# A change to a kernel

A Trainium2 kernel in Tile for eight cores. Each change is traced through the code before it is run; then its result is given, and at the end why.

## The inputs

From the reference program:

~~~python
D_MODEL = 1024
BATCH = 1
SEQ = 512
DEPTH = 1
GRID_W = 64
CTX_LEN = 256
ATTN_HEADS = 4
ATTN_QK_DIM = 64
ATTN_V_DIM = 2 * ATTN_QK_DIM
ATTN_WIDTH = ATTN_HEADS * ATTN_V_DIM
QKV_WIDTH = 3 * ATTN_WIDTH
AXIS_DIM = ATTN_QK_DIM // 2
ROPE_THETA = 10000.0
Q_BLOCK = 128
POOL_WIDTH = D_MODEL - ATTN_WIDTH
POOL_WINDOWS = (2, 4, 8, 16)
N_POOL_GROUPS = len(POOL_WINDOWS)
POOL_GROUP = POOL_WIDTH // N_POOL_GROUPS
IN_WIDTH = QKV_WIDTH + POOL_WIDTH
N_EXPERTS = 64
TOP_K = 8
N_GROUPS = 8
TOPK_GROUPS = 4
EXPERT_DIM = 256
SHARED_DIM = 256
ROUTED_SCALE = 2.5
EXPERT_BLOCK = 256
EPS = 1e-6
kernel_name = "hybrid_diffattn_pool_moe_dit_layer"
_drawn_inputs = setup_float32
def setup_float32(seed: int = 0) -> dict:
    key = jax.random.key(0)
    ks = jax.random.split(key, 32)
    f32 = jnp.float32
    L, D, E, F, FS = DEPTH, D_MODEL, N_EXPERTS, EXPERT_DIM, SHARED_DIM
    def nrm(k, shape, scale=1.0):
        return jax.random.normal(k, shape, f32) * scale
    def gain(k, shape, s=0.05):
        return 1.0 + s * jax.random.normal(k, shape, f32)
    return {
        "x": nrm(ks[0], (BATCH, SEQ, D)),
        "c": nrm(ks[1], (BATCH, D)),
        "ctx": nrm(ks[2], (BATCH, CTX_LEN, D)),
        "c_ctx": nrm(ks[3], (D,)),
        "w_ada": nrm(ks[4], (L, D, 6 * D), D ** -0.5),
        "b_ada": nrm(ks[5], (L, 6 * D), 0.01),
        "g_pre_mix": gain(ks[6], (L, D)),
        "g_post_mix": gain(ks[7], (L, D)),
        "g_pre_ffn": gain(ks[8], (L, D)),
        "g_post_ffn": gain(ks[9], (L, D)),
        "w_in": nrm(ks[10], (L, D, IN_WIDTH), D ** -0.5),
        "lambda_q1": nrm(ks[11], (L, ATTN_QK_DIM), 0.1),
        "lambda_k1": nrm(ks[12], (L, ATTN_QK_DIM), 0.1),
        "lambda_q2": nrm(ks[13], (L, ATTN_QK_DIM), 0.1),
        "lambda_k2": nrm(ks[14], (L, ATTN_QK_DIM), 0.1),
        "g_subln": gain(ks[15], (L, ATTN_V_DIM)),
        "w_pool": nrm(ks[16], (L, N_POOL_GROUPS, POOL_GROUP, POOL_GROUP), POOL_GROUP ** -0.5),
        "b_pool": nrm(ks[17], (L, POOL_WIDTH), 0.01),
        "pool_scale": gain(ks[18], (L, POOL_WIDTH), 0.1),
        "w_out": nrm(ks[19], (L, D, D), D ** -0.5),
        "w_router": nrm(ks[20], (L, D, E), D ** -0.5),
        "router_bias": nrm(ks[21], (L, E), 0.01),
        "w_e_gate": nrm(ks[22], (L, E, D, F), D ** -0.5),
        "w_e_up": nrm(ks[23], (L, E, D, F), D ** -0.5),
        "w_e_down": nrm(ks[24], (L, E, F, D), F ** -0.5),
        "w_sh_gate": nrm(ks[25], (L, D, FS), D ** -0.5),
        "w_sh_up": nrm(ks[26], (L, D, FS), D ** -0.5),
        "w_sh_down": nrm(ks[27], (L, FS, D), FS ** -0.5),
    }
def setup_float32(seed=0):
    import zlib
    import numpy as np
    out = dict(_drawn_inputs(seed))
    spreads = {}
    factors = {}
    for name, (base, spread) in spreads.items():
        noise = np.random.default_rng([zlib.crc32(name.encode()), seed]).standard_normal(out[name].shape)
        drawn = base * np.exp(spread * noise) if base else spread * noise
        out[name] = __import__('jax').numpy.asarray(drawn.astype(out[name].dtype))
    for name, factor in factors.items():
        out[name] = (out[name] * factor).astype(out[name].dtype)
    return out
def setup_inputs():
    return {k: jnp.asarray(v).astype(jnp.bfloat16) for k, v in setup_float32(0).items()}
~~~

## The kernel

This version passes the check below.

~~~python
import numpy as np
import concourse.bass as bass
import concourse.tile as tile
from concourse import mybir
BF = mybir.dt.bfloat16
F16 = mybir.dt.float16
F32 = mybir.dt.float32
I32 = mybir.dt.int32
U32 = mybir.dt.uint32
ET = mybir.EngineType
ALU = mybir.AluOpType
ACTF = mybir.ActivationFunctionType
AX = mybir.AxisListType
GROUPS = [list(range(8))]
EPS = 1e-6
def input_shard_spec():
    allax = ("core_a", "core_b", "hbm")
    return {
        "w_ada": (None, None, allax),
        "w_pool": (None, ("core_a", "core_b"), "hbm", None),
        "b_pool": (None, ("core_a", "core_b")),
        "pool_scale": (None, ("core_a", "core_b")),
    }
def _rope_table():
    ch = np.arange(64)
    axis, j = ch // 32, ch % 16
    freqs = 10000.0 ** (-np.arange(0, 32, 2, dtype=np.float32) / 32.0)
    t = np.arange(512)
    pos = np.where(axis[:, None] == 0, (t // 64)[None, :], (t % 64)[None, :]).astype(np.float32)
    ang = pos * freqs[j][:, None]
    sign = np.where((ch % 32) < 16, -1.0, 1.0)[:, None]
    return np.concatenate([np.cos(ang), sign * np.sin(ang)], 0).astype(np.float16)
def _bands():
    t = np.arange(512)
    out = []
    for w in (2, 4, 8, 16):
        lo = np.clip(t - w // 2, 0, 512)
        hi = np.clip(t + (w - w // 2), 0, 512)
        m = ((t[None] >= lo[:, None]) & (t[None] < hi[:, None])) / (hi - lo)[:, None] - np.eye(512)
        out.append(m.T)
    m = np.stack(out).reshape(4, 4, 128, 4, 128)
    blocks = [m[:, 0, :, 0], m[:, 1, :, 1], m[:, 3, :, 3], m[:, 0, :, 1], m[:, 1, :, 0]]
    return np.stack(blocks, 2).astype(np.float16)
def _consts():
    p = np.arange(128)
    tri = (p[:, None] < p[None, :]).astype(np.float32)
    iota1 = np.tile(np.arange(128, dtype=np.float32), (128, 1))
    c32 = np.zeros((128, 16), np.float32)
    c32[:, 0] = p
    for t in range(4):
        c32[:, 1 + t] = t * 128 + p - 512
    c32[:, 5:10] = np.array([0, 128, 256, 384, 512], np.float32)
    for q in range(2):
        c32[:, 10 + q] = 2.5 * ((p // 64) == q)
    eye = np.zeros((128, 112), np.float32)
    eye[p, 48 + p % 16] = 1.0
    pair = ((p[:, None] % 64) == (p[None, :] % 64)).astype(np.float32)
    return np.concatenate([tri, iota1, eye], 1).astype(np.float16), c32, pair
def kernel(tc, ins, outs):
    nc = tc.nc
    x, ctx = ins["x"][0], ins["ctx"][0]
    V, S, T, P = nc.vector, nc.scalar, nc.tensor, nc.gpsimd
    rope_d = nc.inline_tensor(_rope_table(), name="ropetab")
    band_d = nc.inline_tensor(_bands(), name="bandtab")
    id_d = nc.inline_tensor(np.eye(128, dtype=np.float16), name="ident16c")
    c16n, c32n, pairn = _consts()
    c16_d = nc.inline_tensor(c16n, name="c16tab")
    c32_d = nc.inline_tensor(c32n, name="c32tab")
    pair_d = nc.inline_tensor(pairn, name="pairtab")
    hxr_d = nc.dram_tensor("hxr_rows", [640, 1024], BF)
    acc_d = nc.dram_tensor("acc_rows", [640, 1024], BF)
    pid = nc.sync.partition_id()
    with tc.sbuf_pool(name="main", bufs=1) as sb, tc.psum_pool(name="psA", bufs=4) as pa, tc.psum_pool(name="psB", bufs=2) as pb:
        def st(shape, dt, name):
            return sb.tile(shape, dt, name=name)
        p1_cm = tc.sbuf_pool(name="ph1", bufs=1)
        p1 = p1_cm.__enter__()
        def st1(shape, dt, name):
            return p1.tile(shape, dt, name=name)
        def rsqrt(out_ap, in_ap, n, nm):
            l = sb.tile(list(out_ap.shape), F32, name="ln" + nm)
            S.activation(out=l[:], in_=in_ap, func=ACTF.Ln, scale=1.0 / n, bias=epsb[0:out_ap.shape[0], :])
            S.activation(out=out_ap, in_=l[:], func=ACTF.Exp, scale=-0.5)
        def mm_ps(shape=(128, 512), dt=F32, name="mm"):
            return pa.tile(list(shape), dt, name=name, tag="mm")
        order = tc.manual_schedule()
        order.__enter__()
        def after(dma, producer):
            tc.add_manual_dep(dma.ins, producer.ins.name, mybir.DependencyInfo(mybir.DependencyClass.Sync, mybir.DependencyReason.DATA), reason="load kept off the DMA rings until then")
        def warm(n, rhs):
            w_ps = mm_ps((128, 512), F32, "warm")
            for _ in range(n):
                T.matmul(w_ps[:], rhs[:, 0:128], rhs, start=True, stop=True)
        S.preload_act_table_set("natural_log_exp_and_others")
        cst = st([16, 128], BF, "cst")
        nc.sync.dma_start(out=cst[0:8, :], in_=ins["c"][0].rearrange("(k p) -> k p", p=128))
        nc.sync.dma_start(out=cst[8:16, :], in_=ins["c_ctx"].rearrange("(k p) -> k p", p=128))
        id16 = st([128, 128], F16, "id16")
        nc.sync.dma_start(out=id16[:], in_=id_d[:, :])
        xt = st1([128, 6, 1024], BF, "xt")
        def load_x(t):
            nc.sync.dma_start(out=xt[:, 2 * t:2 * t + 2, :], in_=x[t * 256:(t + 1) * 256, :].rearrange("(t p) d -> p t d", p=128))
        load_x(0)
        wada = st1([128, 8, 768], BF, "wada")
        wa = ins["w_ada"][0].rearrange("(k p) c -> p k c", p=128)
        for hh in range(4):
            nc.sync.dma_start(out=wada[:, 2 * hh:2 * hh + 2, :], in_=wa[:, 2 * hh:2 * hh + 2, :])
        load_x(1)
        nc.sync.dma_start(out=xt[:, 4:6, :], in_=ctx[:, :].rearrange("(t p) d -> p t d", p=128))
        vst = st1([83, 128], BF, "vst")
        P.dma_start(out=vst[0:48, :], in_=ins["b_ada"][0].rearrange("(k p) -> k p", p=128))
        for n_, nm in enumerate(("g_pre_mix", "g_post_mix", "g_pre_ffn", "g_post_ffn")):
            P.dma_start(out=vst[48 + 8 * n_:56 + 8 * n_, :], in_=ins[nm][0].rearrange("(k p) -> k p", p=128))
        P.dma_start(out=vst[80:81, :], in_=ins["g_subln"][:, :])
        P.dma_start(out=vst[81:82, :], in_=ins["b_pool"][:, :])
        P.dma_start(out=vst[82:83, :], in_=ins["pool_scale"][:, :])
        epsb = st([128, 1], F32, "epsb")
        V.memset(epsb[:], EPS)
        onec = st([128, 1], F32, "onec")
        V.memset(onec[:], 1.0)
        ones_b = st([128, 128], BF, "ones_b")
        V.memset(ones_b[:], 1.0)
        ones_h = st([128, 128], F16, "ones_h")
        V.memset(ones_h[:], 1.0)
        onesf = st([1, 128], F32, "onesf")
        V.memset(onesf[:], 1.0)
        kT = st1([65, 768], F16, "kT")
        V.memset(kT[64:65, :], 1.0)
        M = st([128, 5, 8], F16, "M")
        V.memset(M[:, 4, :], 0.0)
        zt = sb.tile([128, 512], BF, name="zt", tag="hxo")
        V.memset(zt[:], 0.0)
        idb = st([128, 128], BF, "idb")
        V.tensor_copy(out=idb[:], in_=id16[:])
        psc = mm_ps([128, 16], BF)
        T.transpose(psc[:], cst[:], idb[0:16, 0:16])
        ce = st([128, 16], F32, "ce")
        S.activation(out=ce[:], in_=psc[:], func=ACTF.Exp, scale=-1.0)
        V.tensor_scalar(out=ce[:], in0=ce[:], scalar1=1.0, scalar2=None, op0=ALU.add)
        V.reciprocal(out=ce[:], in_=ce[:])
        cs = st([128, 8, 2], F16, "cs")
        V.tensor_tensor(out=cs[:].rearrange("p k v -> p v k"), in0=psc[:].rearrange("p (v k) -> p v k", v=2), in1=ce[:].rearrange("p (v k) -> p v k", v=2), op=ALU.mult)
        ss = st([128, 6], F32, "ss")
        junk = st1([128, 1024], BF, "junk")
        junk2 = st1([128, 1024], BF, "junk2")
        rs = st([128, 6], F32, "rs")
        xn = xt[:].bitcast(F16)
        px = [pb.tile([128, 4, 512], F16, name=f"px{i}", tag="s2") for i in range(2)]
        def norm_pair(t):
            S.activation(out=junk[:], in_=xt[:, t, :], func=ACTF.Square, accum_out=ss[:, t:t + 1])
            V.scalar_tensor_tensor(out=junk2[:], in0=xt[:, t + 1, :], scalar=1.0, in1=xt[:, t + 1, :], op0=ALU.mult, op1=ALU.mult, accum_out=ss[:, t + 1:t + 2])
            if t < 4:
                rsqrt(rs[:, t:t + 2], ss[:, t:t + 2], 1024, f"x{t}")
        def norm_scale(t):
            V.tensor_scalar(out=xn[:, t, :], in0=xt[:, t, :], scalar1=rs[:, t:t + 1], scalar2=None, op0=ALU.mult)
        def x_transposes(t):
            for u in (t, t + 1):
                for k in range(8):
                    T.transpose(px[k // 4][:, k % 4, u * 128:(u + 1) * 128], xn[:, u, k * 128:(k + 1) * 128], id16[:])
        norm_pair(0)
        norm_scale(0)
        norm_scale(1)
        psm = [mm_ps([128, 6, 2], name=f"psm{i}") for i in range(2)]
        for i, ks in enumerate((range(6), range(6, 8))):
            for b in range(6):
                for k in ks:
                    T.matmul(psm[i][:, b, :], wada[:, k, b * 128:(b + 1) * 128], cs[:, k, :], start=(k == ks[0]), stop=(k == ks[-1]))
        mymod = st([128, 12], F32, "mymod")
        V.tensor_copy(out=mymod[:], in_=psm[0][:].rearrange("p b v -> p (b v)"))
        my_i = V.tensor_tensor(out=mymod[:], in0=mymod[:], in1=psm[1][:].rearrange("p b v -> p (b v)"), op=ALU.add)
        x_transposes(0)
        warm(3, xn[:, 0, 0:512])
        allmod = st([128, 8, 12], F32, "allmod")
        with tc.collective(replica_groups=GROUPS, shared_outs=[allmod[:]], sems=1) as cc:
            inc = cc.remote_dma_broadcast_einops(allmod[:], mymod[:], remote_sem=cc.sems[0], repeat="R p f -> S p R f")
            cc.wait_inc(cc.sems[0], inc, acquire=[allmod[:]])
        norm_pair(2)
        norm_scale(2)
        norm_scale(3)
        psv = mm_ps([128, 83], BF)
        T.transpose(psv[:], vst[:], idb[0:83, 0:83])
        vT = st([128, 83], F32, "vT")
        V.tensor_copy(out=vT[:], in_=psv[:])
        x_transposes(2)
        mT = st([128, 48, 2], F32, "mT")
        mT_i = V.tensor_tensor(out=mT[:], in0=allmod[:].rearrange("p r (b v) -> p (r b) v", v=2), in1=vT[:, 0:48].unsqueeze(2).to_broadcast([128, 48, 2]), op=ALU.add)
        gpre, gpost, gpref, gpostf = (vT[:, 48 + 8 * n_:56 + 8 * n_] for n_ in range(4))
        Amix = st([128, 8, 2], F32, "Amix")
        V.scalar_tensor_tensor(out=Amix[:], in0=mT[:, 8:16, :], scalar=1.0, in1=gpre.unsqueeze(2).to_broadcast([128, 8, 2]), op0=ALU.add, op1=ALU.mult)
        norm_pair(4)
        hT = st1([128, 8, 768], F16, "hT")
        warm(3, xn[:, 0, 0:512])
        for k in (4, 0, 5, 1, 6, 2, 3, 7):
            if 4 <= k < 7:
                S.activation(out=hT[:, k, 0:512], in_=px[k // 4][:, k % 4, :], func=ACTF.Identity, scale=Amix[:, k, 0:1], bias=mT[:, k, 0:1])
            else:
                V.tensor_scalar(out=hT[:, k, 0:512], in0=px[k // 4][:, k % 4, :], scalar1=Amix[:, k, 0:1], scalar2=mT[:, k, 0:1], op0=ALU.mult, op1=ALU.add)
        rsqrt(rs[:, 4:6], ss[:, 4:6], 1024, "x4")
        norm_scale(4)
        norm_scale(5)
        win = ins["w_in"][0].rearrange("(k p) c -> p k c", p=128)
        wq = st1([128, 8, 128], BF, "wq")
        wk = st1([128, 8, 128], BF, "wk")
        wvp = st1([128, 8, 192], BF, "wvp")
        ld = nc.sync.dma_start(out=wq[:, :, 0:64], in_=win[:, :, bass.ds(pid * 64, 64)])
        after(ld, my_i)
        nc.sync.dma_start(out=wk[:, :, 0:64], in_=win[:, :, bass.ds(pid * 64 + 512, 64)])
        rope = st1([128, 512], F16, "rope")
        nc.sync.dma_start(out=rope[:], in_=rope_d[:, :])
        nc.sync.dma_start(out=wvp[:, :, 0:128], in_=win[:, :, bass.ds((pid // 2) * 128 + 1024, 128)])
        nc.sync.dma_start(out=wvp[:, :, 128:192], in_=win[:, :, bass.ds(pid * 64 + 1536, 64)])
        band = st1([128, 5, 128], F16, "band")
        nc.sync.dma_start(out=band[:], in_=band_d[bass.ds(pid // 2, 1), :, :].rearrange("o p b n -> p (o b) n"))
        wpl = st1([64, 128], BF, "wpl")
        nc.sync.dma_start(out=wpl[:], in_=ins["w_pool"][0, 0])
        xo_b = st([64, 1024], BF, "xo_b")
        nc.sync.dma_start(out=xo_b[:], in_=x[bass.ds(pid * 64, 64), :])
        lamv = st([1, 4, 64], BF, "lamv")
        wout = sb.tile([128, 8, 1024], BF, name="wout", tag="big")
        wov = ins["w_out"][0].rearrange("(k p) c -> p k c", p=128)
        for hh in range(4):
            nc.sync.dma_start(out=wout[:, 2 * hh:2 * hh + 2, :], in_=wov[:, 2 * hh:2 * hh + 2, :])
        wr = st([128, 8, 64], BF, "wr")
        rb = st([128, 64], BF, "rb")
        c16 = st([128, 368], F16, "c16")
        c32 = st([128, 16], F32, "c32")
        par = st([128, 1], F32, "par")
        nc.sync.dma_start(out=par[:], in_=c32_d[:, bass.ds(pid % 2 + 10, 1)])
        pairm = st([128, 128], F32, "pairm")
        wsgu = sb.tile([128, 2, 8, 256], BF, name="wsgu", tag="sgu")
        wsg, wsu = wsgu[:, 0], wsgu[:, 1]
        wsd = st([128, 2, 1024], BF, "wsd")
        nc.sync.dma_start(out=wsg, in_=ins["w_sh_gate"][0].rearrange("(k p) c -> p k c", p=128))
        nc.sync.dma_start(out=wsu, in_=ins["w_sh_up"][0].rearrange("(k p) c -> p k c", p=128))
        nc.sync.dma_start(out=wsd[:], in_=ins["w_sh_down"][0].rearrange("(k p) c -> p k c", p=128))
        weg, weu, wed = {}, {}, {}
        def alloc_expert(e, alloc):
            weg[e] = alloc([128, 8, 256], BF, f"weg{e}")
            weu[e] = alloc([128, 8, 256], BF, f"weu{e}")
            wed[e] = alloc([128, 2, 1024], BF, f"wed{e}")
        def load_part(e, i, producer=None):
            dst, nm = ((weg, "w_e_gate"), (weu, "w_e_up"), (wed, "w_e_down"))[i]
            i_ = nc.sync.dma_start(out=dst[e][:], in_=ins[nm][0][bass.ds(pid + 8 * e, 1)].rearrange("o (k p) c -> p (o k) c", p=128))
            if producer is not None:
                after(i_, producer)
        def load_expert(e, producer=None):
            for i in range(3):
                load_part(e, i, producer if i == 0 else None)
        for e in range(5):
            alloc_expert(e, st)
        load_expert(0)
        for d_, t0, n_ in ((hxr_d, 512, 2), (acc_d, 0, 4), (acc_d, 256, 6)):
            nc.sync.dma_start(out=d_[t0:t0 + n_ * 64, :].rearrange("(p a) (b c) -> p (a b) c", p=128, c=512) if n_ != 2 else d_[512:640, :].rearrange("p (b c) -> p b c", c=512), in_=zt[:].unsqueeze(1).to_broadcast([128, n_, 512]))
        for w_ in (wq, wk):
            src = w_[:, :, 0:64].rearrange("p k (a h c) -> p k a h c", a=2, h=2)
            dst = w_[:, :, 64:128].rearrange("p k (a h c) -> p k a h c", a=2, h=2)
            for h_ in range(2):
                P.tensor_copy(out=dst[:, :, :, h_, :], in_=src[:, :, :, 1 - h_, :])
        for n_, nm in enumerate(("lambda_q1", "lambda_k1", "lambda_q2", "lambda_k2")):
            P.dma_start(out=lamv[:, n_, :], in_=ins[nm][:, :])
        P.dma_start(out=rb[:], in_=ins["router_bias"][0:1, :].to_broadcast([128, 64]))
        P.dma_start(out=c16[:], in_=c16_d[:, :])
        P.dma_start(out=c32[:], in_=c32_d[:, :])
        P.dma_start(out=pairm[:], in_=pair_d[:, :])
        P.dma_start(out=wr[:], in_=ins["w_router"][0].rearrange("(k p) c -> p k c", p=128))
        qT = st1([65, 512], F16, "qT")
        def proj(w_):
            ps = mm_ps()
            for n_, k in enumerate((4, 0, 5, 1, 6, 2, 3, 7)):
                T.matmul(ps[:], w_[:, k, :], hT[:, k, 0:512], start=(n_ == 0), stop=(n_ == 7))
            return ps
        def rope_apply(ps, o_):
            tmp = p1.tile([128, 512], F16, name="ropetmp", tag="ropetmp", bufs=2)
            V.tensor_tensor(out=tmp[:], in0=ps[:], in1=rope[:], op=ALU.mult)
            V.tensor_tensor(out=o_[0:64, 0:512], in0=tmp[0:64, :], in1=tmp[64:128, :], op=ALU.add)
        psq_ = proj(wq)
        pc = [mm_ps([128, 4, 256], F16, name=f"pc{i}") for i in range(2)]
        for k in range(8):
            for u in (4, 5):
                T.transpose(pc[k // 4][:, k % 4, (u - 4) * 128:(u - 3) * 128], xn[:, u, k * 128:(k + 1) * 128], id16[:])
        rope_apply(psq_, qT)
        psk_ = proj(wk)
        for k in (4, 0, 5, 1, 6, 2, 7, 3):
            if k >= 4:
                V.tensor_scalar(out=hT[:, k, 512:768], in0=pc[k // 4][:, k % 4, :], scalar1=Amix[:, k, 1:2], scalar2=mT[:, k, 1:2], op0=ALU.mult, op1=ALU.add)
            else:
                S.activation(out=hT[:, k, 512:768], in_=pc[k // 4][:, k % 4, :], func=ACTF.Identity, scale=Amix[:, k, 1:2], bias=mT[:, k, 1:2])
        rope_apply(psk_, kT)
        v16 = st1([128, 6, 128], F16, "v16")
        p16 = st1([128, 4, 64], F16, "p16")
        def vproj(j):
            n_ = 192 if j < 4 else 128
            ps = mm_ps([128, 192])
            for k in range(8):
                T.matmul(ps[:, 0:n_], hT[:, k, j * 128:(j + 1) * 128], wvp[:, k, 0:n_], start=(k == 0), stop=(k == 7))
            S.copy(out=v16[:, j, :], in_=ps[:, 0:128])
            if j < 4:
                S.copy(out=p16[:, j, :], in_=ps[:, 128:192])
        negm = st([128, 4], F32, "negm")
        dg = st1([128, 4, 128], F16, "dg")
        def rowmax_mm(t):
            ps = pb.tile([128, 1024], F32, name="s2", tag="s2")
            T.matmul(ps[:, 0:512], qT[0:64, t * 128:(t + 1) * 128], kT[0:64, 0:512], start=True, stop=True)
            T.matmul(ps[:, 512:768], qT[0:64, t * 128:(t + 1) * 128], kT[0:64, 512:768], start=True, stop=True)
            return ps
        def rowmax_red(t, ps):
            V.tensor_reduce(out=negm[:, t:t + 1], in_=ps[:, 0:768], axis=AX.X, op=ALU.max, negate=True)
            if t < 3:
                S.activation(out=dg[:, t, :], in_=id16[:], func=ACTF.Copy, scale=negm[:, t:t + 1])
            else:
                V.tensor_scalar(out=dg[:, t, :], in0=id16[:], scalar1=negm[:, t:t + 1], scalar2=None, op0=ALU.mult)
        psk2 = mm_ps([64, 256])
        for n_, k in enumerate((4, 0, 5, 1, 6, 2, 7, 3)):
            T.matmul(psk2[:], wk[:, k, 0:64], hT[:, k, 512:768], start=(n_ == 0), stop=(n_ == 7))
        S.copy(out=kT[0:64, 512:768], in_=psk2[:])
        def max_row(t0, t1):
            psr = mm_ps()
            w_ = slice(t0 * 128, t1 * 128)
            T.matmul(psr[64:65, w_], ones_h[:, 0:1], dg[:, t0:t1, :].rearrange("p t q -> p (t q)"), start=True, stop=True)
            S.copy(out=qT[64:65, w_], in_=psr[64:65, w_])
        m0 = rowmax_mm(0)
        m1 = rowmax_mm(1)
        rowmax_red(0, m0)
        rowmax_red(1, m1)
        vproj(0)
        m2 = rowmax_mm(2)
        rowmax_red(2, m2)
        vproj(1)
        m3 = rowmax_mm(3)
        max_row(0, 2)
        rowmax_red(3, m3)
        vproj(2)
        max_row(2, 4)
        pT = st1([128, 6, 512], F16, "pT")
        pz = st1([128, 512], F16, "pz")
        def sT(jj):
            ps = pb.tile([128, 2, 512], F32, name="sT", tag="s2")
            for j in (2 * jj, 2 * jj + 1):
                T.matmul(ps[:, j % 2, :], kT[:, j * 128:(j + 1) * 128], qT[:], start=True, stop=True)
            S.activation(out=pT[:, 2 * jj:2 * jj + 2, :], in_=ps[:], func=ACTF.Exp, scale=0.125)
        def pv(jj):
            for j in (2 * jj, 2 * jj + 1):
                T.matmul(psO[:], v16[:, j, :], pT[:, j, :], start=(j == 0), stop=(j == 5))
                if j == 1:
                    V.tensor_tensor(out=pz[:], in0=pT[:, 0, :], in1=pT[:, 1, :], op=ALU.add)
                elif 1 < j < 4:
                    V.tensor_tensor(out=pz[:], in0=pz[:], in1=pT[:, j, :], op=ALU.add)
        send = st1([128, 8, 128], F16, "send")
        pbias = st([128, 1], F32, "pbias")
        V.scalar_tensor_tensor(out=pbias[:], in0=vT[:, 81:82], scalar=0.5, in1=vT[:, 82:83], op0=ALU.mult, op1=ALU.mult)
        sT(0)
        sT(1)
        vproj(3)
        psD = mm_ps([64, 512])
        for b in range(4):
            bl = [(b - 1, 3)] * (b > 0) + [(b, 0 if b == 0 else 2 if b == 3 else 1)] + [(b + 1, 4)] * (b < 3)
            for n_, (t, i) in enumerate(bl):
                T.matmul(psD[:, b * 128:(b + 1) * 128], p16[:, t, :], band[:, i, :], start=(n_ == 0), stop=(n_ == len(bl) - 1))
        dT = st1([64, 512], F16, "dT")
        V.tensor_copy(out=dT[:], in_=psD[:])
        sT(2)
        vproj(4)
        psO = mm_ps()
        pv(0)
        psY = mm_ps()
        T.matmul(psY[:], wpl[:], dT[:], start=True, stop=True)
        V.tensor_scalar(out=send[:, :, 64:128], in0=psY[:].rearrange("p (s t) -> p s t", s=8), scalar1=vT[:, 82:83], scalar2=pbias[:], op0=ALU.mult, op1=ALU.add)
        vproj(5)
        pv(1)
        psZ = mm_ps()
        T.matmul(psZ[:], ones_h[:], pz[:], start=True, stop=False)
        for j in (4, 5):
            T.matmul(psZ[:], ones_h[:], pT[:, j, :], start=False, stop=(j == 5))
        pv(2)
        zr = st1([128, 512], F32, "zr")
        lt = st([1, 2, 64], F32, "lt")
        lv = lamv[:].rearrange("o (a b) d -> o a b d", b=2)
        V.tensor_tensor(out=lt[:], in0=lv[:, :, 0, :], in1=lv[:, :, 1, :], op=ALU.mult)
        ls = st([1, 2], F32, "ls")
        V.tensor_reduce(out=ls[:], in_=lt[:], axis=AX.X, op=ALU.add)
        for h_ in range(2):
            cs_ = slice(h_ * 256, (h_ + 1) * 256)
            S.activation(out=zr[:, cs_], in_=psZ[:, cs_], func=ACTF.Ln)
            S.activation(out=zr[:, cs_], in_=zr[:, cs_], func=ACTF.Exp, scale=-1.0)
            send_i = V.tensor_tensor(out=send[:, 4 * h_:4 * h_ + 4, 0:64], in0=psO[:, cs_].rearrange("p (s t) -> p s t", s=4), in1=zr[:, cs_].rearrange("p (s t) -> p s t", s=4), op=ALU.mult)
        le = st([1, 2], F32, "le")
        S.activation(out=le[:], in_=ls[:], func=ACTF.Exp)
        ll = st([1, 1], F32, "ll")
        V.scalar_tensor_tensor(out=ll[:], in0=le[:, 1:2], scalar=-0.2, in1=le[:, 0:1], op0=ALU.add, op1=ALU.subtract)
        recv = st([128, 8, 128], F16, "recv")
        with tc.collective(replica_groups=GROUPS, shared_outs=[recv[:]], sems=1) as cc:
            inc = cc.remote_dma_broadcast_einops(recv[:], send[:], remote_sem=cc.sems[0], rearrange="R p S f -> S p R f")
            cc.wait_inc(cc.sems[0], inc, acquire=[recv[:]])
        load_expert(1, send_i)
        load_expert(2)
        load_expert(3)
        load_part(4, 0)
        psl = mm_ps([128, 1])
        T.matmul(psl[:], onesf[:], ll[:], start=True, stop=True)
        nlam = st([128, 1], F32, "nlam")
        V.tensor_copy(out=nlam[:], in_=psl[:])
        xo = st([128, 8, 64], BF, "xo")
        psx = mm_ps([128, 8, 64], BF)
        for k in range(8):
            T.transpose(psx[:, k, :], xo_b[:, k * 128:(k + 1) * 128], idb[0:64, 0:64])
        V.tensor_copy(out=xo[:], in_=psx[:])
        ga32 = st([128, 8], F32, "ga32")
        V.scalar_tensor_tensor(out=ga32[:], in0=mT[:, 16:24, 0], scalar=1.0, in1=gpost, op0=ALU.mult, op1=ALU.mult)
        gf32 = st([128, 8], F32, "gf32")
        V.scalar_tensor_tensor(out=gf32[:], in0=mT[:, 40:48, 0], scalar=1.0, in1=gpostf, op0=ALU.mult, op1=ALU.mult)
        Af = st([128, 8], F32, "Af")
        V.scalar_tensor_tensor(out=Af[:], in0=mT[:, 32:40, 0], scalar=1.0, in1=gpref, op0=ALU.add, op1=ALU.mult)
        gsub = st([128, 1], F32, "gsub")
        V.tensor_scalar(out=gsub[:], in0=vT[:, 80:81], scalar1=0.8, scalar2=None, op0=ALU.mult)
        dgf = sb.tile([128, 8, 128], F16, name="dgf", tag="tf", bufs=2)
        idf = st([128, 128], F32, "idf")
        V.tensor_copy(out=idf[:], in_=id16[:])
        for k in range(8):
            V.tensor_scalar(out=dgf[:, k, :], in0=id16[:], scalar1=gf32[:, k:k + 1], scalar2=None, op0=ALU.mult)
        psgf = mm_ps([128, 512], name="gfr")
        for h_ in range(2):
            T.matmul(psgf[h_ * 64:(h_ + 1) * 64, :], ones_h[:, 0:64], dgf[:, h_ * 4:(h_ + 1) * 4, :].rearrange("p k d -> p (k d)"), start=True, stop=True)
        gfr = st([128, 512], F32, "gfr")
        S.copy(out=gfr[:], in_=psgf[:])
        warm(3, pT[:, 0, :])
        p1_cm.__exit__(None, None, None)
        p2_cm = tc.sbuf_pool(name="ph2", bufs=1)
        p2 = p2_cm.__enter__()
        def st2(shape, dt, name):
            return p2.tile(shape, dt, name=name)
        for e in range(5, 8):
            alloc_expert(e, st2)
        GU = [pb.tile([128, 2, 512], F32, name=f"GU{f}", tag="s2") for f in range(2)]
        Hc = [p2.tile([128, 2, 512], F16, name=f"Hc{i}") for i in range(2)]
        for f in range(2):
            S.activation(out=GU[f][:].rearrange("p a n -> p (a n)"), in_=onec[:].to_broadcast([128, 1024]), func=ACTF.Copy, scale=0.0)
        rv = recv[:].rearrange("p (h i) f -> p h i f", i=2)
        a = st([128, 4, 64], F32, "a")
        a_i = V.scalar_tensor_tensor(out=a[:], in0=rv[:, :, 1, 0:64], scalar=nlam[:], in1=rv[:, :, 0, 0:64], op0=ALU.mult, op1=ALU.add)
        asq = st([128, 4, 64], BF, "asq")
        V.tensor_tensor(out=asq[:], in0=a[:], in1=a[:], op=ALU.mult)
        aT = st([128, 8, 64], F16, "aT")
        V.tensor_tensor(out=aT[:, 4:8, :], in0=rv[:, :, 0, 64:128], in1=rv[:, :, 1, 64:128], op=ALU.add)
        psa = mm_ps([128, 256])
        T.matmul(psa[:], ones_b[:], asq[:].rearrange("p h t -> p (h t)"), start=True, stop=True)
        ra = st([128, 256], F32, "ra")
        rsqrt(ra[:], psa[:], 128, "a")
        psy = mm_ps([128, 8, 64])
        for d in range(8):
            for k in range(4, 8):
                T.matmul(psy[:, d, :], wout[:, k, d * 128:(d + 1) * 128], aT[:, k, :], start=(d == 0 and k == 4), stop=False)
        V.scalar_tensor_tensor(out=aT[:, 0:4, :], in0=a[:], scalar=gsub[:], in1=ra[:].rearrange("p (h t) -> p h t", h=4), op0=ALU.mult, op1=ALU.mult)
        for d in range(8):
            for k in range(4):
                T.matmul(psy[:, d, :], wout[:, k, d * 128:(d + 1) * 128], aT[:, k, :], start=False, stop=(d == 7 and k == 3))
        def bcd(v):
            return v[:].unsqueeze(2).to_broadcast([128, 8, 64])
        def bct(v):
            return v[:].unsqueeze(1).to_broadcast([128, 8, 64])
        def rms(src_ap, nm):
            sq = sb.tile([128, 8, 64], BF, name="sq" + nm, tag="sq")
            S.activation(out=sq[:], in_=src_ap, func=ACTF.Square)
            psn = mm_ps([128, 64])
            for k in range(8):
                T.matmul(psn[:], ones_b[:], sq[:, k, :], start=(k == 0), stop=(k == 7))
            r = st([128, 64], F32, "r" + nm)
            rsqrt(r[:], psn[:], 1024, nm)
            return r
        r1 = rms(psy[:], "1")
        t1 = sb.tile([128, 8, 64], F32, name="t1", tag="tf", bufs=2)
        V.tensor_tensor(out=t1[:], in0=psy[:], in1=bcd(ga32), op=ALU.mult)
        x1 = st([128, 8, 64], F32, "x1")
        V.tensor_tensor(out=t1[:], in0=t1[:], in1=bct(r1), op=ALU.mult)
        V.tensor_tensor(out=x1[:], in0=t1[:], in1=xo[:], op=ALU.add)
        r2 = rms(x1[:], "2")
        t2 = sb.tile([128, 8, 64], F32, name="t2", tag="tf", bufs=2)
        V.tensor_tensor(out=t2[:], in0=x1[:], in1=bcd(Af), op=ALU.mult)
        V.tensor_tensor(out=t2[:], in0=t2[:], in1=bct(r2), op=ALU.mult)
        hx = st([128, 8, 64], F16, "hx")
        V.tensor_tensor(out=hx[:], in0=t2[:], in1=mT[:, 24:32, 0:1].to_broadcast([128, 8, 64]), op=ALU.add)
        psr2 = mm_ps([128, 64])
        for k in range(8):
            for h_ in range(2):
                T.matmul(psr2[h_ * 64:(h_ + 1) * 64, :], hx[:, k, :], wr[:, k, :], start=(k == 0), stop=(k == 7))
        psh = mm_ps([128, 512], F16)
        for k in range(8):
            T.transpose(psh[(k // 4) * 64:(k // 4) * 64 + 64, (k % 4) * 128:(k % 4) * 128 + 128], hx[:, k, :], id16[:])
        hxrow = sb.tile([128, 512], BF, name="hxrow", tag="hxo")
        V.tensor_copy(out=hxrow[:], in_=psh[:])
        with tc.collective(replica_groups=GROUPS, shared_outs=[hxr_d[0:512, :]], sems=1) as cc:
            inc = 0
            for h_ in range(2):
                inc += cc.remote_dma_broadcast_einops(hxr_d[0:512, h_ * 512:(h_ + 1) * 512], hxrow[h_ * 64:(h_ + 1) * 64, :], remote_sem=cc.sems[0], repeat="R p d -> S (R p) d")
            cc.wait_inc(cc.sems[0], inc, acquire=[hxr_d[0:512, :]])
        psg = mm_ps([128, 4, 64], name="shp")
        for a_, w_ in enumerate((wsg, wsu)):
            for f in range(2):
                for k in range(8):
                    T.matmul(psg[:, a_ * 2 + f, :], w_[:, k, f * 128:(f + 1) * 128], hx[:, k, :], start=(k == 0), stop=(k == 7))
        ex = st([128, 64], F32, "ex")
        S.activation(out=ex[:], in_=psr2[:], func=ACTF.Exp, scale=-1.0)
        sc = st([128, 64], F32, "sc")
        S.activation(out=ex[:], in_=ex[:], func=ACTF.Ln, bias=onec[:])
        S.activation(out=sc[:], in_=ex[:], func=ACTF.Exp, scale=-1.0)
        bi = st([128, 64], F32, "bi")
        V.tensor_tensor(out=bi[:], in0=sc[:], in1=rb[:], op=ALU.add)
        g8 = st([128, 8, 8], F32, "g8")
        for g in range(8):
            V.max(out=g8[:, g, :], in_=bi[:, g * 8:(g + 1) * 8])
        gs = st([128, 8], F32, "gs")
        V.tensor_tensor(out=gs[:], in0=g8[:, :, 0], in1=g8[:, :, 1], op=ALU.add)
        gt = st([128, 8], F32, "gt")
        V.max(out=gt[:], in_=gs[:])
        pen = st([128, 8], F32, "pen")
        V.tensor_scalar(out=pen[:], in0=gs[:], scalar1=gt[:, 3:4], scalar2=-1e30, op0=ALU.is_lt, op1=ALU.mult)
        mb = st([128, 8, 8], F32, "mb")
        V.tensor_tensor(out=mb[:], in0=bi[:].rearrange("p (g e) -> p g e", g=8), in1=pen[:].unsqueeze(2).to_broadcast([128, 8, 8]), op=ALU.add)
        et = st([128, 8], F32, "et")
        V.max(out=et[:], in_=mb[:].rearrange("p g e -> p (g e)"))
        gw = st([128, 64], F32, "gw")
        wsum = st([128, 1], F32, "wsum")
        V.scalar_tensor_tensor(out=gw[:], in0=mb[:].rearrange("p g e -> p (g e)"), scalar=et[:, 7:8], in1=sc[:], op0=ALU.is_ge, op1=ALU.mult, accum_out=wsum[:])
        wrec = st([128, 1], F32, "wrec")
        V.reciprocal(out=wrec[:], in_=wsum[:])
        G = st([128, 8, 8], F16, "G")
        G_i = V.tensor_scalar(out=G[:].rearrange("p s e -> p e s"), in0=gw[:].rearrange("p (e s) -> p e s", e=8), scalar1=wrec[:], scalar2=par[:], op0=ALU.mult, op1=ALU.mult)
        Gr = st([128, 8, 8], F16, "Gr")
        with tc.collective(replica_groups=GROUPS, shared_outs=[Gr[:]], sems=1) as cc:
            inc = cc.remote_dma_broadcast_einops(Gr[:], G[:], remote_sem=cc.sems[0], rearrange="R p S f -> S p R f")
            cc.wait_inc(cc.sems[0], inc, acquire=[Gr[:]])
        hsh = st([128, 2, 64], F16, "hsh")
        sgs = st([128, 2, 64], F32, "sgs")
        S.activation(out=sgs[:], in_=psg[:, 0:2, :], func=ACTF.Silu)
        V.tensor_tensor(out=hsh[:], in0=psg[:, 2:4, :], in1=sgs[:], op=ALU.mult)
        psx1 = mm_ps([128, 512], name="x1r")
        for k in range(8):
            T.transpose(psx1[(k // 4) * 64:(k // 4) * 64 + 64, (k % 4) * 128:(k % 4) * 128 + 128], x1[:, k, :], idf[:])
        x1r = st([128, 512], F32, "x1r")
        x1r_i = V.tensor_copy(out=x1r[:], in_=psx1[:])
        load_part(4, 1, x1r_i)
        load_part(4, 2)
        load_part(5, 0)
        Gp = Gr[:].rearrange("p (t i) e -> p t i e", i=2)
        Gt = st([128, 4, 8], F32, "Gt")
        Gt_i = V.tensor_tensor(out=Gt[:], in0=Gp[:, :, 0, :], in1=Gp[:, :, 1, :], op=ALU.add)
        Mt = st([128, 4, 8], F16, "Mt")
        V.tensor_scalar(out=M[:, 0:4, :], in0=Gt[:], scalar1=0.0, scalar2=None, op0=ALU.is_gt)
        V.tensor_tensor(out=Mt[:], in0=M[:, 0:4, :], in1=c32[:, 1:5].unsqueeze(2).to_broadcast([128, 4, 8]), op=ALU.mult)
        psp = mm_ps([128, 5, 8], name="psp")
        T.matmul(psp[:].rearrange("p t e -> p (t e)"), c16[:, 0:128], M[:].rearrange("p t e -> p (t e)"), start=True, stop=False)
        for t in range(4):
            T.matmul(psp[:, t + 1:5, :], ones_h[:], M[:, t:t + 1, :].to_broadcast([128, 4 - t, 8]), start=False, stop=(t == 3))
        s0 = st([128, 4, 8], F32, "s0")
        pi = st([128, 4, 8], I32, "pi")
        V.tensor_copy(out=pi[:], in_=psp[:, 0:4, :])
        V.tensor_scalar(out=pi[:], in0=pi[:], scalar1=127, scalar2=None, op0=ALU.bitwise_and)
        V.tensor_copy(out=s0[:], in_=pi[:])
        cni = st([1, 8], I32, "cni")
        V.tensor_scalar(out=cni[:], in0=psp[0:1, 4, :], scalar1=1.0, scalar2=None, op0=ALU.max)
        def counts(*engines):
            return nc.values_load_multi_w_load_instructions(cni[0:1, :], engines=list(engines), min_val=0, max_val=512, skip_runtime_bounds_check_because="a count of 512 tokens, clamped to at least 1")[1]
        Sel = p2.tile([128, 8, 4, 128], F16, name="Sel", tag="XT", bufs=2)
        psV = mm_ps([128, 8, 8], name="psV")
        idx = st([128, 8, 4], U32, "idx")
        wS = st([128, 8, 4], F32, "wS")
        isz = st([128, 8, 4], F32, "isz")
        BW = st([128, 4, 8, 2, 4], F16, "BW")
        def sel(e):
            for t in range(4):
                V.tensor_scalar(out=Sel[:, e, t, :], in0=c16[:, 128:256], scalar1=s0[:, t, e:e + 1], scalar2=None, op0=ALU.is_equal)
        def slots(e):
            for t in range(4):
                T.matmul(psV[:, e, :], Sel[:, e, t, :], BW[:, t, e].rearrange("p a b -> p (a b)"), start=(t == 0), stop=(t == 3))
        def index(e0, e1):
            es = slice(e0, e1)
            V.tensor_scalar(out=isz[:, es], in0=psV[:, es, 0:4], scalar1=0.0, scalar2=c32[:, 0:1], op0=ALU.is_equal, op1=ALU.mult)
            V.scalar_tensor_tensor(out=idx[:, es], in0=psV[:, es, 0:4], scalar=512.0, in1=isz[:, es], op0=ALU.add, op1=ALU.add)
            return V.tensor_copy(out=wS[:, es], in_=psV[:, es, 4:8])
        sel(0)
        p0 = st([128, 4, 8], F32, "p0")
        V.tensor_tensor(out=p0[:], in0=psp[:, 0:4, :], in1=s0[:], op=ALU.subtract)
        J4 = st([128, 32, 4], F16, "J4")
        V.tensor_tensor(out=J4[:], in0=p0[:].rearrange("p t e -> p (t e)").unsqueeze(2).to_broadcast([128, 32, 4]), in1=c32[:, 5:9].unsqueeze(1).to_broadcast([128, 32, 4]), op=ALU.is_equal)
        BWv = BW[:].rearrange("p t e a j -> p (t e) a j")
        V.tensor_tensor(out=BWv[:, :, 0, :], in0=J4[:], in1=Mt[:].rearrange("p t e -> p (t e)").unsqueeze(2).to_broadcast([128, 32, 4]), op=ALU.mult)
        V.tensor_tensor(out=BWv[:, :, 1, :], in0=J4[:], in1=Gt[:].rearrange("p t e -> p (t e)").unsqueeze(2).to_broadcast([128, 32, 4]), op=ALU.mult)
        def gather(dst, e, j):
            P.indirect_dma_start(dst, None, hxr_d[:, :], bass.IndirectOffsetOnAxis(ap=idx[:, e, j:j + 1], axis=0))
        sgt = [sb.tile([128, 512], F32, name=f"sgc{f}", tag="tf", bufs=2) for f in range(2)]
        for f in range(2):
            P.memset(sgt[f][:], 0.0)
        Xg, XTt = {}, {}
        XgB = sb.tile([128, 4, 1024], BF, name="XgB", tag="sgu")
        def nest(n_, fn, then=None):
            with tc.If(n_ > 128) as arm:
                fn(1)
                if then is not None:
                    then()
                with tc.If(n_ > 256):
                    fn(2)
                    with tc.If(n_ > 384):
                        fn(3)
            if then is not None:
                with arm.Else():
                    then()
        def stage_g(e):
            for j in range(2):
                Xg[e, j] = p2.tile([128, 1024], BF, name=f"Xg{e}_{j}", tag="Xg", bufs=8)
                Xg[e, 2 + j] = XgB[:, e % 3 if j == 0 else 3, :]
            gather(Xg[e, 0][:], e, 0)
        def stage_gx(e):
            nest(nP[e], lambda j: gather(Xg[e, j][:] if j < 2 else Xg[e, j], e, j))
        def stage_t(e, base=True, extra=True, then=None):
            if base:
                XTt[e] = p2.tile([128, 8, 512], BF, name=f"XT{e}", tag="XT", bufs=2)
            def one(j):
                pt = mm_ps([128, 8, 128], BF, name="xtp")
                for k in range(8):
                    T.transpose(pt[:, k, :], Xg[e, j][:, k * 128:(k + 1) * 128], idb[:])
                xt_i = V.tensor_copy(out=XTt[e][:, :, j * 128:(j + 1) * 128], in_=pt[:])
                if j == 0 and e < 5:
                    load_part(*((5, 1), (5, 2), (6, 0), (6, 1), (6, 2))[e], xt_i)
            if base:
                one(0)
            if extra:
                nest(nT[e], one, then)
        def stage_gu(e, f):
            for a_, w_ in enumerate((weg[e], weu[e])):
                for k in range(8):
                    T.matmul(GU[f][:, a_, :].shape_from_register(shn[e]), w_[:, k, f * 128:(f + 1) * 128], XTt[e][:, k, :].shape_from_register(shn[e]), start=(k == 0), stop=(k == 7))
        def stage_h(e, f):
            sg = sgt[f]
            S.activation(out=sg[:].shape_from_register(shs[e]), in_=GU[f][:, 0, :].shape_from_register(shs[e]), func=ACTF.Silu)
            V.tensor_tensor(out=Hc[e % 2][:, f, :], in0=GU[f][:, 1, :], in1=sg[:], op=ALU.mult)
        def stage_d(e, then=None):
            prev = []
            def one(j):
                Y = p2.tile([128, 1024], BF, name="Y", tag="Y" if j == 0 else "Yx", bufs=3 if j == 0 else 2)
                for n_ in range(2):
                    py = mm_ps(name="py")
                    for f in range(2):
                        T.matmul(py[:], Hc[e % 2][:, f, j * 128:(j + 1) * 128], wed[e][:, f, n_ * 512:(n_ + 1) * 512], start=(f == 0), stop=(f == 1))
                    if n_ == 0:
                        S.activation(out=Y[:, 0:512], in_=py[:], func=ACTF.Identity, scale=wS[:, e, j:j + 1])
                    else:
                        y_i = V.tensor_scalar(out=Y[:, 512:1024], in0=py[:], scalar1=wS[:, e, j:j + 1], scalar2=None, op0=ALU.mult)
                if j == 0 and e < 3:
                    load_part(7, e, y_i)
                sc_ = P.indirect_dma_start(acc_d[:, :], bass.IndirectOffsetOnAxis(ap=idx[:, e, j:j + 1], axis=0), Y[:], None, compute_op=ALU.add)
                for p_ in prev:
                    tc.declare_no_dep(sc_.ins, p_.ins, reason="chunks of one expert hold distinct tokens, and only its last chunk has unfilled slots")
                prev.append(sc_)
            one(0)
            nest(nn[e], one, then)
        warm(5, weg[0][:, 0:2, :].rearrange("p a b -> p (a b)"))
        slots(0)
        sel(1)
        index(0, 1)
        stage_g(0)
        slots(1)
        sel(2)
        index(1, 2)
        stage_g(1)
        nP = counts(ET.Pool)
        nT = counts(ET.PE, ET.DVE)
        nn = counts(ET.PE, ET.Activation, ET.Pool, ET.DVE)
        shn = [T.shape_register(e) for e in range(8)]
        for e in range(8):
            T.move_shape([shn[e]], [[(1, nn[e])]])
        shs = [S.shape_register(e) for e in range(8)]
        for e in range(8):
            S.move_shape([shs[e]], [[(1, nn[e])]])
        slots(2)
        sel(3)
        slots(3)
        sel(4)
        ix_i = index(2, 4)
        stage_gx(0)
        stage_gx(1)
        stage_g(2)
        slots(4)
        warm(1, weg[0][:, 0:2, :].rearrange("p a b -> p (a b)"))
        sel(5)
        stage_t(0)
        slots(5)
        stage_gu(0, 0)
        sel(6)
        slots(6)
        sel(7)
        slots(7)
        index(4, 8)
        stage_gx(2)
        stage_g(3)
        stage_gx(3)
        for e in range(8):
            if e + 4 < 8:
                stage_g(e + 4)
                stage_gx(e + 4)
            if e == 0:
                stage_t(1)
                stage_gu(0, 1)
                stage_h(0, 0)
            elif e + 1 < 8:
                stage_h(e - 1, 1)
                stage_t(e + 1, then=lambda: stage_gu(e, 0))
                stage_h(e, 0)
                stage_d(e - 1, then=lambda: stage_gu(e, 1))
            else:
                stage_h(6, 1)
                stage_gu(7, 0)
                stage_gu(7, 1)
                stage_h(7, 0)
                stage_h(7, 1)
                stage_d(6)
        big = sb.tile([128, 2, 4, 512], BF, name="big", tag="big")
        eyeb = st([128, 112], BF, "eyeb")
        cc_cm = tc.collective(replica_groups=GROUPS, shared_outs=[big[:]], sems=4)
        cc = cc_cm.__enter__()
        stage_d(7)
        S.preload_act_table_set("natural_log_exp_and_others")
        psf = mm_ps([128, 512], name="fin")
        for h_ in range(2):
            for f in range(2):
                T.matmul(psf[h_ * 64:(h_ + 1) * 64, :], hsh[:, f, :], wsd[:, f, h_ * 512:(h_ + 1) * 512], start=(f == 0), stop=False)
        accv = acc_d[0:512, :]
        V.tensor_copy(out=eyeb[:], in_=c16[:, 256:368])
        warm = mm_ps([128, 512], name="warm")
        for _ in range(22):
            T.matmul(warm[:], idb[:], wed[7][:, 0, 0:512], start=True, stop=True)
        pieces = [(h_, g2) for g2 in range(2) for h_ in range(2)]
        incs = []
        for i, (h_, g2) in enumerate(pieces):
            src = acc_d[0:512, h_ * 512:(h_ + 1) * 512].rearrange("(s g p) d -> s g p d", s=8, g=4)[:, 2 * g2:2 * g2 + 2]
            incs.append(cc.remote_dma_broadcast_einops(big[:, h_, 2 * g2:2 * g2 + 2, :], src, remote_sem=cc.sems[i], rearrange="R S g p d -> S (R p) g d"))
        for i, (h_, g2) in enumerate(pieces):
            cc.wait_inc(cc.sems[i], incs[i], acquire=[big[:, h_, 2 * g2:2 * g2 + 2, :]])
        cc_cm.__exit__(None, None, None)
        for h_, g2 in pieces:
            for g in (2 * g2, 2 * g2 + 1):
                T.matmul(psf[h_ * 64:(h_ + 1) * 64, :], eyeb[:, 48 - 16 * g:112 - 16 * g], big[:, h_, g, :], start=False, stop=(g == 3))
        mj = sb.tile([128, 512], BF, name="mj", tag="sq")
        mss = st([128, 1], F32, "mss")
        S.activation(out=mj[:], in_=psf[:], func=ACTF.Square, accum_out=mss[:])
        t3 = sb.tile([128, 512], F32, name="t3", tag="tf", bufs=2)
        V.tensor_tensor(out=t3[:], in0=psf[:], in1=gfr[:], op=ALU.mult)
        psq = mm_ps([128, 1], name="psq")
        T.matmul(psq[:], pairm[:], mss[:], start=True, stop=True)
        r3 = st([128, 1], F32, "r3")
        rsqrt(r3[:], psq[:], 1024, "3")
        orow = sb.tile([128, 512], BF, name="orow", tag="hxo")
        V.scalar_tensor_tensor(out=orow[:], in0=t3[:], scalar=r3[:], in1=x1r[:], op0=ALU.mult, op1=ALU.add)
        oall = sb.tile([128, 2, 8, 512], BF, name="oall", tag="big")
        oall = oall[:, 0]
        with tc.collective(replica_groups=GROUPS, shared_outs=[oall], sems=2) as cc:
            incs = [cc.remote_dma_broadcast_einops(oall[h_ * 64:(h_ + 1) * 64], orow[h_ * 64:(h_ + 1) * 64, :], remote_sem=cc.sems[h_], repeat="R p f -> S p R f") for h_ in range(2)]
            for h_ in range(2):
                cc.wait_inc(cc.sems[h_], incs[h_], acquire=[oall[h_ * 64:(h_ + 1) * 64]])
        for h_, eng in enumerate((nc.sync, nc.scalar)):
            eng.dma_start(out=outs[0][0].rearrange("(r p) d -> p r d", p=64)[:, :, h_ * 512:(h_ + 1) * 512], in_=oall[h_ * 64:(h_ + 1) * 64])
        order.__exit__(None, None, None)
        p2_cm.__exit__(None, None, None)
~~~

## The check

Each version is built for the chip and then run in the instruction-level simulator with its race detector on. The run must end, and the outputs must be finite and agree with the reference within bounds. A version can fail by a data race, a semaphore race, a deadlock, NaN or inf, wrong values, a read of memory that it has not written, or a refusal by the build. The simulator fills memory that was never written with NaN and refuses most reads of bytes that still belong to an earlier tile. Tile gives a tile its slot at its first write; tiles of one tag take their slots in the order in which the code first writes them, while other ready work may be reordered; a deadlock over slots is found when the kernel is built.

## Change 1, to the kernel above

~~~diff
--- before.py
+++ after.py
@@ -685,8 +685,11 @@
         slots(5)
         stage_gu(0, 0)
         sel(6)
+        stage_t(1)
         slots(6)
         sel(7)
+        stage_gu(0, 1)
+        stage_h(0, 0)
         slots(7)
         index(4, 8)
         stage_gx(2)
@@ -697,9 +700,7 @@
                 stage_g(e + 4)
                 stage_gx(e + 4)
             if e == 0:
-                stage_t(1)
-                stage_gu(0, 1)
-                stage_h(0, 0)
+                continue
             elif e + 1 < 8:
                 stage_h(e - 1, 1)
                 stage_t(e + 1, then=lambda: stage_gu(e, 0))
~~~

### Trace

1. Hunk 1 inserts `stage_t(1)` between `sel(6)` and `slots(6)`; it touches `XTt[1]` (tag "XT", `bufs=2`), `xtp` PSUM tiles (tag "mm", 4 slots), `Xg[1, j]` and the load `(5, 2)`. It also inserts `stage_gu(0, 1)` and `stage_h(0, 0)` between `sel(7)` and `slots(7)`; they touch `GU[1]`, `GU[0]`, `sgt[0]` and `Hc[0]`. Hunk 2 replaces those three calls in the loop's e == 0 branch by `continue`, which still follows `stage_g(4)` and `stage_gx(4)`.

2. Data for the moved calls. `Xg[1, 0]` is gathered by `stage_g(1)` and the further chunks by `stage_gx(1)`, both ahead of the new place. `nT`, `shn` and `shs` are set before `slots(2)`. `XTt[0]` is written by `stage_t(0)`, and `GU` is filled by the two Copy activations. `sgt` is zeroed by `P.memset`. Every new read has a writer ahead of it under its own name.

3. PSUM. Tag "mm" has four slots and `psV` holds one until `index(4, 8)`. `psp` is last read in `p0`. Each `xtp` is transposed into, copied out and then free. `GU` keeps the two "s2" slots throughout. Nothing runs out here.

4. Loop order. Trip e = 0 now gives only `stage_g(4)`, `stage_gx(4)` and `continue`. Trip 1 begins `stage_h(0, 1)`, which needs `GU[1]` from `stage_gu(0, 1)`, issued earlier now. A middle trip, e = 4, and the last, e = 7, are textually unchanged. Load `(5, 2)` still follows `(5, 1)`. No break.

5. SBUF tag "XT". `Sel = p2.tile([128, 8, 4, 128], F16, name="Sel", tag="XT", bufs=2)` is 8·4·128·2 = 8192 bytes per partition; `XT{e}`, [128, 8, 512] BF, is 8192 bytes too. First writes on this tag run: `sel(0)` takes slot 0 for `Sel`; the copy in `stage_t(0)` takes slot 1 for `XT0`; `XT1` is third. Question: which slot is free for `XT1` at its new place?

6. Candidate slot 1: `XT0` is still read by `stage_gu(0, 1)`, which stands after `stage_t(1)` in the new text, and by nothing later. So slot 1 cannot be free before that call. Candidate slot 0: `Sel` is read by `slots(6)` and `slots(7)` and written by `sel(7)`, all three after `stage_t(1)` now. A tile is released only after all its accessors. Neither slot is free at the new place.

7. Before the change `stage_t(1)` stood in the loop, behind `slots(7)` and `index(4, 8)`, so `Sel` had had its last reader and slot 0 could pass to `XT1`. That order is what the diff reverses.

8. Does a queue order close the circle? The first write of `XT1` is `V.tensor_copy(out=XTt[e][:, :, j * 128:(j + 1) * 128], in_=pt[:])` on VectorE. `sel(7)` is four `V.tensor_scalar` calls writing `Sel`, placed after it. The code sits inside `order = tc.manual_schedule()`, so the written order is the intended one. The Trainium skill's PSUM page states that the VectorE queue is strict FIFO. The copy therefore waits for the release of `Sel`, which waits for `slots(7)`, which reads what `sel(7)` writes, which stands behind the copy on the same queue.

9. Could ready work be drawn forward instead? `sel(7)` and `slots(7)` do not depend on `XT1`, so a free scheduler could pull them ahead. But the manual schedule is still open here, entered near the top and left only at the end. `stage_t(1)` also contains `nest(nT[1], one)`, a run-time If on PE and DVE whose body writes `XT1`; `sel(7)` and the last `slots` calls would have to cross that block as well. The slot 1 way is no better: `stage_gu(0, 1)` on PE stands behind the same If. The circle stays closed whatever the token counts, because the base `one(0)` is unconditional.

10. Weighing: data, PSUM and loop order hold. The slot cycle on tag "XT" is independent of timing and data, and it comes before any simulation since the build allocates slots. The only doubt is whether the scheduler would depart from the written order. The forecast is a deadlock over the "XT" slots, found in the build.

Verdict before the run: it deadlocks (chance of passing: 4 in 100).

### Result

The version deadlocked.

~~~text
concourse.bass_interp.DeadlockException: Deadlock detected!
Tile XT1_1211 (needed by I-1221, InstTensorCopy from kernel.py::620) is waiting for a slot of tag 'XT' of pool 'ph2' (bufs=2); all of that tag's slots are held by Sel_922, XT0_1142.
If the tiles on a line above must be live at the same time, raise bufs= for their tag or give some of them another tag.
Core 0, ins I-1222, InstDMACopy from kernel.py::243 deadlocked waiting for instruction I-1221, InstTensorCopy from kernel.py::620 to complete in instruction I-1222
Core 0, ins I-1223, BassTileConditionalBlock from kernel.py::595 deadlocked waiting for instruction I-1221, InstTensorCopy from kernel.py::620 to start in instruction I-1223
Core 0, ins I-1256, InstMatmult from kernel.py::573 deadlocked waiting for instruction I-1223, BassTileConditionalBlock from kernel.py::595 to start in instruction I-1256
Core 0, ins I-1257, InstMatmult from kernel.py::573 deadlocked waiting for instruction I-1256, InstMatmult from kernel.py::573 to start in instruction I-1257
Core 0, ins I-1258, InstMatmult from kernel.py::573 deadlocked waiting for instruction I-1257, InstMatmult from kernel.py::573 to start in instruction I-1258
Core 0, ins I-1260, InstTensorScalarPtr from kernel.py::570 deadlocked waiting for instruction I-1223, BassTileConditionalBlock from kernel.py::595 to start in instruction I-1260
Core 0, ins I-1261, InstTensorScalarPtr from kernel.py::570 deadlocked waiting for instruction I-1260, InstTensorScalarPtr from kernel.py::570 to start in instruction I-1261
Core 0, ins I-1262, InstTensorScalarPtr from kernel.py::570 deadlocked waiting for instruction I-1261, InstTensorScalarPtr from kernel.py::570 to start in instruction I-1262
Core 0, ins I-1263, InstTensorScalarPtr from kernels/tile_own_f
~~~

## Trying a fix

Steps 5 to 8 found it: XT1_1211, first written by copy I-1221, waits while Sel_922 and XT0_1142 hold both 'XT' slots. One cure is that the readers of `Sel` precede `stage_t(1)`; a tag of its own would cost 8192 more bytes per partition. The message is cut after I-1263.

~~~diff
--- before.py
+++ after.py
@@ -686,10 +686,10 @@
         stage_gu(0, 0)
         sel(6)
-        stage_t(1)
         slots(6)
         sel(7)
+        slots(7)
+        stage_t(1)
         stage_gu(0, 1)
         stage_h(0, 0)
-        slots(7)
         index(4, 8)
         stage_gx(2)
~~~

After `slots(7)` nothing touches `Sel`, so XT1 takes its slot; XT0 is freed by `stage_gu(0, 1)` before XT2 is written. The three calls still precede `index(4, 8)` and the loop. `psV` stays live across `stage_t(1)`, leaving three "mm" slots for `xtp`, as in `stage_t(0)`. `stage_t(1)` now reads `XgB` ahead of `stage_gx(4)`, which only tightens correctness. No SBUF is added. A hidden second fault is a small risk. Chance of passing: 92 in 100.

The patched version was refused by the build.

~~~text
(Matmult: I-895)Source Kernel "test_kernel:timed_kernel"File "kernel.py",line 537 [INTERNAL_ERROR] [NCC_IBIR151] PSUM partition on transpose matrix multiplication outputs must be 0, got partition 64 instead! - Please open a support ticket at https:/issues/new. You may also be able to obtain more information using the 'XLA_IR_DEBUG' and 'XLA_HLO_DEBUG' environment variables.
~~~

### A second try, on top of the first

The first fault is gone: slots are allocated, and a fault that the deadlock hid shows, in lines the change never touched. Counting back from line 573, the `psV` matmul, line 537 is the `psx1` transpose. For k from 4 to 7, `(k // 4) * 64` starts its output at partition 64, where I-895 is refused: as the message puts it, transpose outputs must start at partition 0. The `psh` transposes have that form too, though no message names them. The kernel was printed as passing with these lines; the message does not explain that. A repair needs the same layout from partition 0: chunks k and k + 4 side by side give 128 columns, so one transpose fills both halves. Two packed tiles on tag "tf" supply this, 2048 and 1024 bytes in its 2048-byte slots.

~~~diff
--- before.py
+++ after.py
@@ -484,6 +484,8 @@
                 T.matmul(psr2[h_ * 64:(h_ + 1) * 64, :], hx[:, k, :], wr[:, k, :], start=(k == 0), stop=(k == 7))
         psh = mm_ps([128, 512], F16)
-        for k in range(8):
-            T.transpose(psh[(k // 4) * 64:(k // 4) * 64 + 64, (k % 4) * 128:(k % 4) * 128 + 128], hx[:, k, :], id16[:])
+        hxp = sb.tile([128, 4, 2, 64], F16, name="hxp", tag="tf", bufs=2)
+        V.tensor_copy(out=hxp[:], in_=hx[:].rearrange("p (a k) t -> p k a t", a=2))
+        for k in range(4):
+            T.transpose(psh[:, k * 128:(k + 1) * 128], hxp[:, k, :, :].rearrange("p a t -> p (a t)"), id16[:])
         hxrow = sb.tile([128, 512], BF, name="hxrow", tag="hxo")
         V.tensor_copy(out=hxrow[:], in_=psh[:])
@@ -534,6 +536,8 @@
         V.tensor_tensor(out=hsh[:], in0=psg[:, 2:4, :], in1=sgs[:], op=ALU.mult)
         psx1 = mm_ps([128, 512], name="x1r")
-        for k in range(8):
-            T.transpose(psx1[(k // 4) * 64:(k // 4) * 64 + 64, (k % 4) * 128:(k % 4) * 128 + 128], x1[:, k, :], idf[:])
+        x1p = sb.tile([128, 4, 2, 64], F32, name="x1p", tag="tf", bufs=2)
+        V.tensor_copy(out=x1p[:], in_=x1[:].rearrange("p (a k) t -> p k a t", a=2))
+        for k in range(4):
+            T.transpose(psx1[:, k * 128:(k + 1) * 128], x1p[:, k, :, :].rearrange("p a t -> p (a t)"), idf[:])
         x1r = st([128, 512], F32, "x1r")
         x1r_i = V.tensor_copy(out=x1r[:], in_=psx1[:])
~~~

Every transpose output now starts at partition 0, and row 64·a + t, column 128·k + d still holds chunk 4·a + k. On tag "tf" `hxp` follows t1 and `x1p` follows t2, both finished; `sgc0` and `sgc1` follow once the transposes have read them. No SBUF or PSUM is added. The values pass unchanged. The remaining risk is a further refusal by the build, since it reports one instruction at a time, or an effect of the new order. Chance of passing: 80 in 100.

The patched version passed the check.

The pass confirms the two patches together: the reordering cures the slot cycle, and the build accepts transposes that start at partition 0; nothing was run on a chip. `stage_t(1)` gives up part of its advance, over `slots(6)`, `sel(7)` and `slots(7)`, but still precedes `index(4, 8)`. The `psh` hunk was not tested alone and may be unneeded. "it reports one instruction at a time" is unproven: the message names one.

## Why change 1 failed

The deciding rule comes from the check's text: a tile takes its slot at its first write, and tiles of one tag do so in code order. In the passing kernel `stage_t(1)` stood behind `slots(7)`, the last use of `Sel`.

The refusal of the first patch rests on a separate rule, as its message words it: the output of a transpose matmul must start at PSUM partition 0. It played no part in the deadlock. The passing kernel held the same `psx1` lines, and no run shows why they were refused only later.

On a chip. The build stops while the instructions are being ordered, so no program exists and nothing reaches a chip.

The trace in hindsight. The forecast was right, by the true cause: step 6 decided it, finding live users of both `Sel` and `XT0` after `stage_t(1)`, and step 7 named the earlier protection.

Step 4 is false in "Trip 1 begins `stage_h(0, 1)`": with e + 4 = 5 it begins with `stage_g(5)` and `stage_gx(5)`. The finding does not use it.

Step 8 leaned on the VectorE FIFO rule, but the message shows a build-order wait, so the manual schedule is the ground. Step 9 assumed that the schedule keeps written order; the first result settles this, since I-1256 and I-1260 wait behind the conditional block I-1223.

The trace did not look at the `psx1` transposes, which the change leaves alone. In the patched version both they and the `psh` transposes write from partition 0.

To carry over. When a stage that first writes a new tile is moved earlier under a manual schedule, list the tiles already holding that tag's slots and check that a slot is still untaken or that at least one of them has its last reader and writer before the new place, including tiles of another name sharing the tag.
